# A change to a kernel

A Trainium2 kernel in Tile. Each change is traced through the code before it is run; then its result is given, and at the end why.

## The inputs

From the reference program:

~~~python
D_MODEL = 1024
BATCH = 1
SEQ = 512
DEPTH = 1
D_MIX = 2 * D_MODEL
D_ML = D_MIX // 2
N_ML_HEADS = 4
ML_HEAD_DIM = D_ML // N_ML_HEADS
QK_CONV = 4
ML_CHUNK = 128
D_CV = D_MIX - D_ML
CV_KERNEL = 31
N_IN = 2 * D_ML + D_ML + D_ML + 2 * N_ML_HEADS + 2 * D_CV
D_FF = ((8 * D_MODEL // 3 + 127) // 128) * 128
FFN_KERNEL = 3
N_MOD = 6
EPS = 1e-6
kernel_name = "hymba_style_mlstm_conformer_convffn_block"
_drawn_inputs = setup_inputs
def setup_inputs(seed: int = 0) -> dict:
    key = jax.random.key(seed)
    ks = jax.random.split(key, 24)
    def nrm(k, shape, scale):
        return jax.random.normal(k, shape, jnp.float32) * scale
    def gain(k, shape):
        return 1.0 + nrm(k, shape, 0.05)
    Ly = DEPTH
    fbias = jnp.linspace(3.0, 6.0, N_ML_HEADS, dtype=jnp.float32)[None, :] + nrm(ks[9], (Ly, N_ML_HEADS), 0.1)
    return {
        "x": nrm(ks[0], (BATCH, SEQ, D_MODEL), 1.0),
        "c": nrm(ks[1], (BATCH, D_MODEL), 1.0),
        "ada_w": nrm(ks[2], (Ly, D_MODEL, N_MOD * D_MODEL), 0.5 * D_MODEL ** -0.5),
        "ada_b": nrm(ks[3], (Ly, N_MOD * D_MODEL), 0.02),
        "mix_pre_g": gain(ks[4], (Ly, D_MODEL)),
        "mix_post_g": gain(ks[5], (Ly, D_MODEL)),
        "w_in": nrm(ks[6], (Ly, D_MODEL, N_IN), D_MODEL ** -0.5),
        "qk_conv_w": nrm(ks[7], (Ly, QK_CONV, 2 * D_ML), QK_CONV ** -0.5),
        "qk_conv_b": nrm(ks[8], (Ly, 2 * D_ML), 0.02),
        "igate_b": nrm(ks[10], (Ly, N_ML_HEADS), 0.1),
        "fgate_b": fbias,
        "ml_norm_g": gain(ks[11], (Ly, D_ML)),
        "cv_dw_w": nrm(ks[12], (Ly, CV_KERNEL, D_CV), CV_KERNEL ** -0.5),
        "cv_dw_b": nrm(ks[13], (Ly, D_CV), 0.02),
        "cv_ln_g": gain(ks[14], (Ly, D_CV)),
        "cv_ln_b": nrm(ks[15], (Ly, D_CV), 0.02),
        "w_out": nrm(ks[16], (Ly, D_MIX, D_MODEL), D_MIX ** -0.5),
        "ffn_pre_g": gain(ks[17], (Ly, D_MODEL)),
        "ffn_post_g": gain(ks[18], (Ly, D_MODEL)),
        "ffn_up": nrm(ks[19], (Ly, D_MODEL, 2 * D_FF), D_MODEL ** -0.5),
        "ffn_conv_w": nrm(ks[20], (Ly, FFN_KERNEL, 2 * D_FF), FFN_KERNEL ** -0.5),
        "ffn_conv_b": nrm(ks[21], (Ly, 2 * D_FF), 0.02),
        "ffn_down": nrm(ks[22], (Ly, D_FF, D_MODEL), D_FF ** -0.5),
    }
def setup_inputs(seed=0):
    import zlib
    import numpy as np
    out = dict(_drawn_inputs(seed))
    spreads = {}
    factors = {'mix_pre_g': 3.764,
     'mix_post_g': 3.507,
     'qk_conv_b': 64.0,
     'igate_b': 200.0,
     'ml_norm_g': 5.96,
     'cv_dw_b': 6.54,
     'cv_ln_g': 4.35,
     'cv_ln_b': 22.314,
     'ffn_pre_g': 3.004,
     'ffn_post_g': 3.99,
     'ffn_conv_b': 7.391}
    for name, (base, spread) in spreads.items():
        noise = np.random.default_rng([zlib.crc32(name.encode()), seed]).standard_normal(out[name].shape)
        drawn = base * np.exp(spread * noise) if base else spread * noise
        out[name] = __import__('jax').numpy.asarray(drawn.astype(out[name].dtype))
    for name, factor in factors.items():
        out[name] = (out[name] * factor).astype(out[name].dtype)
    return out
~~~

## The kernel

This version passes the check below.

~~~python
from contextlib import ExitStack
import numpy as np
import concourse.bass as bass
import concourse.tile as tile
from concourse import mybir
from concourse._compat import with_exitstack
from concourse.masks import make_identity
F32 = mybir.dt.float32
F32R = mybir.dt.float32r
BF16 = mybir.dt.bfloat16
AF = mybir.ActivationFunctionType
ALU = mybir.AluOpType
PSUM = bass.MemoryType.PSUM
P = 128
D = 1024
T = 512
KT = D // P
NT = T // P
H = 4
DH = 256
DFF = 2816
NF = DFF // P
CK = 31
EPS = 1e-6
SLOTS = 67
ADAS = 6
WSLOTS = 20
RAWS = 2
VEC = {}
_n = 0
for _name, _w in [
    ("ada_b", 48), ("mix_pre_g", 8), ("mix_post_g", 8), ("ffn_pre_g", 8), ("ffn_post_g", 8),
    ("ml_norm_g", 8), ("cv_dw_b", 8), ("cv_ln_g", 8), ("cv_ln_b", 8), ("qk_conv_b", 16),
    ("ffn_conv_b", 44), ("qk_conv_w", 64), ("cv_dw_w", 248), ("ffn_conv_w", 132), ("gate_b", 32),
]:
    VEC[_name] = (_n, _n + _w)
    _n += _w
NVEC = _n
@with_exitstack
def decoder_layer(ctx, tc, xT, c, adaT, vecs, w_glu, w_qko, w_v, w_g, w_out, w_up, w_down, out):
    nc = tc.nc
    V, S, G, PE = nc.vector, nc.scalar, nc.gpsimd, nc.tensor
    const = ctx.enter_context(tc.tile_pool(name="const", bufs=1))
    slots = ctx.enter_context(tc.tile_pool(name="slots", bufs=SLOTS))
    wpool = ctx.enter_context(tc.tile_pool(name="wpool", bufs=WSLOTS))
    raws = ctx.enter_context(tc.tile_pool(name="raws", bufs=RAWS))
    adas = ctx.enter_context(tc.tile_pool(name="adas", bufs=ADAS))
    small = ctx.enter_context(tc.tile_pool(name="small", bufs=6))
    psum = ctx.enter_context(tc.tile_pool(name="psum", bufs=1, space=PSUM))
    def slot(name, dt=F32):
        return slots.tile([P, T], dt, tag="t", name=name)
    def mmbank(name):
        return psum.tile([P, T], F32, tag="mm", bufs=4, name=name)
    def atbank(name):
        return psum.tile([P, T], F32, tag="at", bufs=2, name=name)
    def cvbank(name):
        return psum.tile([P, T], F32, tag="cv", bufs=2, name=name)
    ident = const.tile([P, P], F32, name="ident")
    make_identity(nc, ident)
    ones = const.tile([P, P], F32, name="ones")
    V.memset(ones, 1.0)
    tri = const.tile([P, P], F32, name="tri")
    G.affine_select(out=tri, in_=ones, pattern=[[1, P]], compare_op=ALU.is_ge, fill=0.0, base=0, channel_multiplier=-1)
    cmask = const.tile([P, P], F32, name="cmask")
    V.memset(cmask, 0.0)
    G.affine_select(out=cmask, in_=cmask, pattern=[[1, P]], compare_op=ALU.is_ge, fill=1e30, base=0, channel_multiplier=-1)
    zero = const.tile([P, 1], F32, name="zero")
    V.memset(zero, 0.0)
    mhalf = const.tile([P, NT], F32, name="mhalf")
    V.memset(mhalf, -0.5)
    ones_r = const.tile([P, 2], F32R, name="ones_r")
    V.tensor_copy(ones_r, ones[:, :2])
    vec = const.tile([P, NVEC], F32, name="vec")
    cb = const.tile([P, D], F32, name="cb")
    xt = [slot(f"x{j}") for j in range(KT)]
    for j in range(KT):
        nc.sync.dma_start(xt[j], xT[:, j, :])
    nc.sync.dma_start(cb, c.partition_broadcast(P))
    nc.sync.dma_start(vec, vecs)
    wg = const.tile([P, KT * 2 * H], F32, name="wg")
    nc.sync.dma_start(wg, w_g)
    def vcol(name, i):
        a = VEC[name][0] + i
        return vec[:, a : a + 1]
    def vcols(name, i, n):
        a = VEC[name][0] + i
        return vec[:, a : a + n]
    S.activation(cb, cb, AF.Silu)
    mod = const.tile([P, 48], F32, name="mod")
    def ada_pair(idx, engines):
        part = small.tile([P, 4], F32, tag="adap", name=f"adap{idx}")
        for i in range(4):
            r = adas.tile([P, T], F32, tag="ada", name=f"ada{idx}_{i}")
            nc.sync.dma_start(r, adaT[idx][:, i * T : (i + 1) * T])
            cc = cb[:, (i % 2) * T : (i % 2 + 1) * T]
            if engines[i // 2] == "v":
                junk = small.tile([P, T], BF16, tag="junk", bufs=1, name=f"junk{idx}_{i}")
                V.scalar_tensor_tensor(out=junk, in0=r, scalar=1.0, in1=cc, op0=ALU.mult, op1=ALU.mult, accum_out=part[:, i : i + 1])
            else:
                G.tensor_tensor(out=r, in0=r, in1=cc, op=ALU.mult)
                S.activation(r, r, AF.Copy, accum_out=part[:, i : i + 1])
        for i in range(2):
            k = 2 * idx + i
            V.scalar_tensor_tensor(out=mod[:, k : k + 1], in0=part[:, 2 * i : 2 * i + 1], scalar=part[:, 2 * i + 1 : 2 * i + 2],
                                   in1=vcol("ada_b", k), op0=ALU.add, op1=ALU.add)
    gs2 = const.tile([P, KT], F32, name="gs2")
    gp1 = const.tile([P, KT], F32, name="gp1")
    gp2 = const.tile([P, KT], F32, name="gp2")
    def w_split(src, name, pool=None, tag="w"):
        n = src.shape[1]
        pool = pool or wpool
        hi = pool.tile([P, T], F32R, tag=tag, name=f"{name}h")
        lo = pool.tile([P, T], F32R, tag=tag, name=f"{name}l")
        S.activation(hi[:, :n], src, AF.Copy)
        G.tensor_tensor(out=lo[:, :n], in0=src, in1=hi[:, :n].bitcast(F32), op=ALU.subtract)
        return hi, lo
    def w_load(view, name, pool=None, tag="w"):
        n = view.shape[1]
        r = raws.tile([P, 2048], F32, tag="raw", name=name)
        nc.sync.dma_start(r[:, :n], view)
        return [w_split(r[:, a : min(a + T, n)], f"{name}_{a}", pool, tag) for a in range(0, n, T)]
    def blk(pieces, b):
        hi, lo = pieces[b // 4]
        a = (b % 4) * P
        return hi[:, a : a + P], lo[:, a : a + P]
    def mm3(ps, a, b, start, stop):
        PE.matmul(ps, a[0], b[0], start=start, stop=False)
        PE.matmul(ps, a[0], b[1], start=False, stop=False)
        PE.matmul(ps, a[1], b[0], start=False, stop=stop)
    def colsum(acc, n, name):
        ps = atbank(name)
        for i in range(n // P):
            PE.matmul(ps[:, i : i + 1], acc[:, i * P : (i + 1) * P], ones[:, :1], start=True, stop=True)
        return ps
    def bcast(col, n, name):
        ps = atbank(name)
        for i in range(n // P):
            PE.matmul(ps[:, i * P : (i + 1) * P], col[:, i : i + 1].to_broadcast([P, P]), ident, start=True, stop=True)
        return ps
    def rms_bcast(ps, n, scale, name):
        m = n // P
        t = small.tile([P, NT], F32, tag="rt", name=f"{name}_t")
        V.tensor_scalar(out=t[:, :m], in0=ps[:, :m], scalar1=scale, scalar2=EPS, op0=ALU.mult, op1=ALU.add)
        r = small.tile([P, NT], F32, tag="rr", name=f"{name}_r")
        G.tensor_tensor(out=r[:, :m], in0=t[:, :m], in1=mhalf[:, :m], op=ALU.pow)
        return bcast(r, n, f"{name}_b")
    def rms_factor(acc, n, scale, name):
        return rms_bcast(colsum(acc, n, f"{name}_s"), n, scale, name)
    xs = atbank("rx_s")
    for j in range(KT):
        sq = slot(f"xsq{j}")
        S.activation(sq, xt[j], AF.Square)
        for tt in range(NT):
            PE.matmul(xs[:, tt : tt + 1], sq[:, tt * P : (tt + 1) * P], ones[:, :1], start=j == 0 and tt == 0, stop=j == KT - 1,
                      skip_group_check=True)
    rps = rms_bcast(xs, T, 1.0 / D, "rx")
    rb = slot("rb")
    S.activation(rb, rps, AF.Copy)
    u = [None] * KT
    def make_u(j, src, n, gs, sh, rb, hi, lo, name):
        t = slots.tile([P, T], F32, tag="t", name=f"{name}t")[:, :n]
        V.scalar_tensor_tensor(out=t, in0=src, scalar=gs, in1=rb, op0=ALU.mult, op1=ALU.mult)
        S.activation(hi, t, AF.Identity, bias=sh)
        V.scalar_tensor_tensor(out=lo, in0=t, scalar=sh, in1=hi.bitcast(F32), op0=ALU.add, op1=ALU.subtract)
    glu_ps = {}
    G0 = 8
    glu_w = {}
    def glu_weights(i):
        glu_w[i] = w_load(w_glu[i], f"wglu{i}", *((slots, "t") if i < G0 // 2 else ()))
    for j in range(KT):
        ada_pair(j, "vv")
        t1 = small.tile([P, 1], F32, tag="t1", name=f"t1_{j}")
        V.tensor_scalar(out=t1, in0=mod[:, 2 * j : 2 * j + 1], scalar1=1.0, scalar2=vcol("mix_pre_g", j), op0=ALU.add, op1=ALU.mult)
        hi, lo = slot(f"uh{j}", F32R), slot(f"ul{j}", F32R)
        make_u(j, xt[j], T, t1, mod[:, 2 * j + 1 : 2 * j + 2], rb, hi, lo, f"u{j}")
        u[j] = (hi, lo)
        if j in (0, 1, 2, 4):
            glu_weights(len(glu_w))
    tiles0 = []
    for i in range(G0):
        bank = mmbank(f"glu{i}") if i < 4 else cvbank(f"glu{i}") if i < 6 else atbank(f"glu{i}")
        tiles0.append((bank, i // 2, i % 2))
    for k in range(KT):
        for ps, pr, half in tiles0:
            mm3(ps, blk(glu_w[pr], half * KT + k), u[k], k == 0, k == KT - 1)
    for ps, pr, half in tiles0:
        glu_ps[pr, half] = ps
    cvx = [None] * KT
    def glu_gate(i):
        t = slot(f"gt{i}")
        S.activation(t, glu_ps[i, 1], AF.Tanh, scale=0.5)
        V.scalar_tensor_tensor(out=t, in0=t, scalar=1.0, in1=glu_ps[i, 0], op0=ALU.add, op1=ALU.mult)
        cvx[i] = t
    def proj(ps, pieces, off):
        for k in range(KT):
            mm3(ps, blk(pieces, off + k), u[k], k == 0, k == KT - 1)
    for i in range(G0 // 2):
        glu_gate(i)
    wgh, wgl = w_split(wg, "wg")
    gps = atbank("gates")
    for k in range(KT):
        gs = slice(k * 2 * H, (k + 1) * 2 * H)
        mm3(gps[: 2 * H, :], (wgh[:, gs], wgl[:, gs]), u[k], k == 0, k == KT - 1)
    grow = slot("grow")[: 2 * H, :]
    S.activation(grow, gps[: 2 * H, :], AF.Copy)
    gtp = atbank("gatesT")
    gv = gtp[:, : NT * 2 * H].rearrange("p (t g) -> p t g", t=NT)
    for tt in range(NT):
        PE.transpose(gv[:, tt, :], grow[:, tt * P : (tt + 1) * P], ident[: 2 * H, : 2 * H])
    gz = const.tile([P, NT, 2 * H], F32, name="gz")
    V.tensor_tensor(out=gz, in0=gv, in1=vcols("gate_b", 0, NT * 2 * H).rearrange("p (t g) -> p t g", t=NT), op=ALU.add)
    def g16(name):
        return const.tile([P, NT, H], F32, name=name)
    fpre = gz[:, :, H : 2 * H]
    fa, fe, fu, fl, fr, lf = (g16(f"g_{i}") for i in ("fa", "fe", "fu", "fl", "fr", "lf"))
    S.activation(fa, fpre, AF.Abs)
    S.activation(fe, fa, AF.Exp, scale=-1.0)
    V.tensor_scalar(out=fu, in0=fe, scalar1=1.0, scalar2=None, op0=ALU.add)
    S.activation(fl, fu, AF.Ln)
    V.reciprocal(fr, fu)
    V.scalar_tensor_tensor(out=fa, in0=fu, scalar=-1.0, in1=fe, op0=ALU.add, op1=ALU.subtract)
    V.tensor_tensor(out=fr, in0=fr, in1=fa, op=ALU.mult)
    V.tensor_tensor(out=fl, in0=fl, in1=fr, op=ALU.subtract)
    V.scalar_tensor_tensor(out=lf, in0=fpre, scalar=0.0, in1=fl, op0=ALU.min, op1=ALU.subtract)
    fps = atbank("fcum")
    fv = fps[:, : NT * H].rearrange("p (t h) -> p t h", t=NT)
    for tt in range(NT):
        for cc in range(tt + 1):
            PE.matmul(fv[:, tt, :], tri if cc == tt else ones, lf[:, cc, :], start=cc == 0, stop=cc == tt)
    Fc, ga = g16("Fc"), g16("ga")
    V.tensor_copy(Fc, fv)
    V.tensor_tensor(out=ga, in0=gz[:, :, :H], in1=Fc, op=ALU.subtract)
    aps = atbank("aT")
    for tt in range(NT):
        PE.matmul(aps[:H, tt * P : (tt + 1) * P], ga[:, tt, :], ident, start=True, stop=True)
    Mr = const.tile([H, T], F32, name="Mr")
    V.tensor_tensor_scan(out=Mr, data0=aps[:H, :], data1=zero[:H, :].to_broadcast([H, T]), initial=0.0, op0=ALU.max, op1=ALU.max)
    mps = atbank("mtok")
    mv = mps[:, : NT * H].rearrange("p (t h) -> p t h", t=NT)
    for tt in range(NT):
        PE.matmul(mv[:, tt, :], Mr[:, tt * P : (tt + 1) * P], ident[:H, :H], start=True, stop=True)
    em = g16("em")
    V.tensor_tensor(out=em, in0=Fc, in1=mv, op=ALU.add)
    S.activation(em, em, AF.Exp, scale=-1.0)
    OFF = [0, 512, 896, 1152]
    NS = [T - cc * P for cc in range(NT)]
    PLACE = [(0, 0), (1, 0), (2, 0), (1, 384)]
    def head_tiles(name, dt):
        three = [slots.tile([P, T], dt, tag="t", name=f"{name}{i}") for i in range(3)]
        return [three[s][:, a : a + n] for (s, a), n in zip(PLACE, NS)]
    E = [None] * H
    def make_E(h):
        mb = atbank(f"Mb{h}")
        PE.matmul(mb, ident[:H, h : h + 1].to_broadcast([H, P]), Mr, start=True, stop=True)
        md = slot(f"Md{h}")
        V.tensor_tensor(out=md.rearrange("p (t m) -> p t m", t=NT), in0=mb.rearrange("p (t m) -> p t m", t=NT),
                        in1=cmask[:, None, :].to_broadcast([P, NT, P]), op=ALU.add)
        E[h] = head_tiles(f"E{h}", F32)
        for cc in range(NT):
            b = ga[:, cc, h : h + 1]
            S.activation(E[h][cc][:, :P], md[:, cc * P : (cc + 1) * P], AF.Exp, bias=b, scale=-1.0)
            if cc < NT - 1:
                S.activation(E[h][cc][:, P:], mb[:, (cc + 1) * P :], AF.Exp, bias=b, scale=-1.0)
    make_E(0)
    make_E(1)
    for i in range(G0 // 2, KT):
        glu_weights(i)
        ada_pair(4 + i, "gg")
        for half in range(2):
            ps = mmbank(f"glu{i}_{half}")
            proj(ps, glu_w[i], half * KT)
            glu_ps[i, half] = ps
        glu_gate(i)
    cvw = const.tile([P, CK * KT], F32, name="cvw")
    V.tensor_scalar(out=cvw, in0=vcols("cv_dw_w", 0, CK * KT), scalar1=0.5, scalar2=None, op0=ALU.mult)
    vh = [[None] * 2 for _ in range(H)]
    def make_v(hf):
        wv = []
        for q in range(2):
            wv += w_load(w_v[2 * hf + q], f"wv{hf}_{q}")
        for h in (2 * hf, 2 * hf + 1):
            for pr in range(2):
                vh[h][pr] = (slot(f"vh{h}_{pr}", F32R), slot(f"vl{h}_{pr}", F32R))
        banks = [mmbank(f"v{hf}_{tt}") for tt in range(NT)]
        for k in range(KT):
            for tt, ps in enumerate(banks):
                ts = slice(tt * P, (tt + 1) * P)
                mm3(ps, (u[k][0][:, ts], u[k][1][:, ts]), wv[k], k == 0, k == KT - 1)
        for tt, ps in enumerate(banks):
            for hh in range(2):
                hi, lo = (x[:, (tt % 2) * DH : (tt % 2 + 1) * DH] for x in vh[2 * hf + hh][tt // 2])
                src = ps[:, hh * DH : (hh + 1) * DH]
                S.activation(hi, src, AF.Copy)
                V.tensor_tensor(out=lo, in0=src, in1=hi.bitcast(F32), op=ALU.subtract)
    def conv4(ps, i, name):
        t = slot(f"{name}c")
        w = lambda tap: vcol("qk_conv_w", tap * 16 + i)
        S.activation(t, ps, AF.Identity, bias=vcol("qk_conv_b", i), scale=w(3))
        for d in range(1, 4):
            V.scalar_tensor_tensor(out=t[:, d:], in0=ps[:, : T - d], scalar=w(3 - d), in1=t[:, d:], op0=ALU.mult, op1=ALU.add)
        S.activation(t, t, AF.Silu)
        hi, lo = slot(f"{name}h", F32R), slot(f"{name}l", F32R)
        S.activation(hi, t, AF.Copy)
        V.tensor_tensor(out=lo, in0=t, in1=hi.bitcast(F32), op=ALU.subtract)
        return hi, lo
    ghalf = const.tile([P, KT], F32, name="ghalf")
    V.tensor_scalar(out=ghalf, in0=vcols("ml_norm_g", 0, KT), scalar1=0.5, scalar2=None, op0=ALU.mult)
    hy = [None] * (2 * KT)
    heads = {}
    def head_load(h):
        pieces = []
        for part in range(3):
            pieces += w_load(w_qko[3 * h + part], f"wqko{h}_{part}")
            if h and part:
                ada_pair(11 + 2 * h + part, "gg")
        heads[h] = (pieces, [], [], [])
    def head_proj(h, i):
        pieces, qs, ks, so = heads[h]
        ps = mmbank(f"qko{h}_{i}")
        proj(ps, pieces, i * KT)
        e = 2 * h + i % 2
        if i < 2:
            qs.append(conv4(ps, e, f"q{h}_{i}"))
        elif i < 4:
            ks.append(conv4(ps, 8 + e, f"k{h}_{i}"))
        else:
            t = slot(f"so{h}_{i}")
            S.activation(t, ps, AF.Tanh, scale=0.5)
            so.append(t)
    def attention(h):
        _, qs, ks, so = heads[h]
        ph, pl = head_tiles(f"ph{h}", F32R), head_tiles(f"pl{h}", F32R)
        for cc in range(NT):
            n = NS[cc]
            sp = atbank(f"s{h}_{cc}")
            for d in range(2):
                kk = tuple(x[:, cc * P : (cc + 1) * P] for x in ks[d])
                qq = tuple(x[:, cc * P :] for x in qs[d])
                mm3(sp[:, :n], kk, qq, d == 0, d == 1)
            pf = slots.tile([P, T], F32, tag="t", name=f"p{h}_{cc}")[:, :n]
            V.scalar_tensor_tensor(out=pf, in0=sp[:, :n], scalar=DH**-0.5, in1=E[h][cc], op0=ALU.mult, op1=ALU.mult)
            S.activation(ph[cc], pf, AF.Copy)
            V.tensor_tensor(out=pl[cc], in0=pf, in1=ph[cc].bitcast(F32), op=ALU.subtract)
            if cc % 2:
                yield
        ssq = small.tile([P, NT], F32, tag="ssq", name=f"ssq{h}")
        dm = small.tile([P, NT], F32, tag="dm", name=f"dm{h}")
        hn = [slot(f"hn{h}_{i}") for i in range(2)]
        for tt in range(NT):
            o = atbank(f"o{h}_{tt}")
            for cc in range(tt + 1):
                a = (tt - cc) * P
                lh, ll = ph[cc][:, a : a + P], pl[cc][:, a : a + P]
                vhi, vlo = (x[:, (cc % 2) * DH : (cc % 2 + 1) * DH] for x in vh[h][cc // 2])
                num, den = o[:, :DH], o[:, DH : DH + 2]
                last = cc == tt
                PE.matmul(num, lh, vhi, start=cc == 0, stop=False, skip_group_check=True)
                PE.matmul(num, lh, vlo, start=False, stop=False, skip_group_check=True)
                PE.matmul(den, lh, ones_r, start=False, stop=False, skip_group_check=True)
                PE.matmul(num, ll, vhi, start=False, stop=last, skip_group_check=True)
                PE.matmul(den, ll, ones_r, start=False, stop=last, skip_group_check=True)
            junk = small.tile([P, DH], F32, tag="junk2", bufs=2, name=f"junko{h}_{tt}")
            hv = hn[tt // 2][:, (tt % 2) * DH : (tt % 2 + 1) * DH]
            S.activation(junk, o[:, :DH], AF.Square, accum_out=ssq[:, tt : tt + 1])
            S.activation(dm[:, tt : tt + 1], o[:, DH : DH + 1], AF.Abs)
            S.activation(hv, o[:, :DH], AF.Copy)
            if tt in (1, 2):
                yield
        rd = small.tile([P, NT], F32, tag="rd", name=f"rd{h}")
        fac = small.tile([P, NT], F32, tag="fac", name=f"fac{h}")
        V.tensor_tensor(out=dm, in0=dm, in1=em[:, :, h], op=ALU.max)
        V.reciprocal(rd, dm)
        V.tensor_tensor(out=ssq, in0=ssq, in1=rd, op=ALU.mult)
        V.tensor_tensor(out=ssq, in0=ssq, in1=rd, op=ALU.mult)
        V.tensor_scalar(out=ssq, in0=ssq, scalar1=1.0 / DH, scalar2=EPS, op0=ALU.mult, op1=ALU.add)
        G.tensor_tensor(out=fac, in0=ssq, in1=mhalf, op=ALU.pow)
        V.tensor_tensor(out=fac, in0=fac, in1=rd, op=ALU.mult)
        for tt in range(NT):
            hv = hn[tt // 2][:, (tt % 2) * DH : (tt % 2 + 1) * DH]
            V.tensor_scalar(out=hv, in0=hv, scalar1=fac[:, tt : tt + 1], scalar2=None, op0=ALU.mult)
        yield
        for e in range(2):
            tp = atbank(f"hT{h}_{e}")
            for tt in range(NT):
                src = hn[tt // 2][:, (tt % 2) * DH + e * P : (tt % 2) * DH + (e + 1) * P]
                PE.transpose(tp[:, tt * P : (tt + 1) * P], src, ident)
            t = so[e]
            V.scalar_tensor_tensor(out=t, in0=t, scalar=1.0, in1=tp, op0=ALU.add, op1=ALU.mult)
            hi, lo = slot(f"hh{h}_{e}", F32R), slot(f"hl{h}_{e}", F32R)
            g = ghalf[:, 2 * h + e : 2 * h + e + 1]
            S.activation(hi, t, AF.Copy, scale=g)
            V.scalar_tensor_tensor(out=lo, in0=t, scalar=g, in1=hi.bitcast(F32), op0=ALU.mult, op1=ALU.subtract)
            hy[2 * h + e] = (hi, lo)
    make_v(0)
    ada_pair(12, "gg")
    head_load(0)
    for i in range(6):
        head_proj(0, i)
    for h in range(H - 1):
        head_load(h + 1)
        steps = attention(h)
        next(steps)
        for i in range(6):
            head_proj(h + 1, i)
            next(steps, None)
        if h == 0:
            make_E(2)
            make_E(3)
            make_v(1)
            ada_pair(13, "gg")
    ys = [None] * KT
    ysum = const.tile([P, T], F32, name="ysum")
    for j in range(KT):
        cp = cvbank(f"cv{j}")
        w = lambda tap: cvw[:, tap * KT + j : tap * KT + j + 1]
        S.activation(cp, cvx[j], AF.Identity, bias=vcol("cv_dw_b", j), scale=w(CK - 1))
        for d in range(1, CK):
            V.scalar_tensor_tensor(out=cp[:, d:], in0=cvx[j][:, : T - d], scalar=w(CK - 1 - d), in1=cp[:, d:], op0=ALU.mult, op1=ALU.add)
        y = cvx[j]
        S.activation(y, cp, AF.Copy)
        if j:
            G.tensor_tensor(out=ysum, in0=ys[0] if j == 1 else ysum, in1=y, op=ALU.add)
        ys[j] = y
    cs = colsum(ysum, T, "ymean")
    nm = small.tile([P, NT], F32, tag="rt", name="nm")
    V.tensor_scalar(out=nm, in0=cs[:, :NT], scalar1=-1.0 / D, scalar2=None, op0=ALU.mult)
    mb = bcast(nm, T, "ymb")
    dsum = slot("dsum")
    prev = None
    for j in range(KT):
        V.tensor_tensor(out=ys[j], in0=ys[j], in1=mb, op=ALU.add)
        sq = slot(f"ysq{j}")
        S.activation(sq, ys[j], AF.Square)
        if j:
            G.tensor_tensor(out=dsum, in0=prev if j == 1 else dsum, in1=sq, op=ALU.add)
        prev = sq
    yb = rms_factor(dsum, T, 1.0 / D, "ry")
    for j in range(KT):
        V.tensor_tensor(out=ys[j], in0=ys[j], in1=yb, op=ALU.mult)
        S.activation(ys[j], ys[j], AF.Silu, bias=vcol("cv_ln_b", j), scale=vcol("cv_ln_g", j))
        hi, lo = slot(f"yh{j}", F32R), slot(f"yl{j}", F32R)
        S.activation(hi, ys[j], AF.Copy)
        V.tensor_tensor(out=lo, in0=ys[j], in1=hi.bitcast(F32), op=ALU.subtract)
        hy[KT + j] = (hi, lo)
    V.tensor_tensor(out=gp1, in0=mod[:, 16:24], in1=vcols("mix_post_g", 0, KT), op=ALU.mult)
    for j in range(KT):
        V.tensor_scalar(out=gs2[:, j : j + 1], in0=mod[:, 24 + 2 * j : 25 + 2 * j], scalar1=1.0,
                        scalar2=vcol("ffn_pre_g", j), op0=ALU.add, op1=ALU.mult)
    HALVES = [slice(0, 256), slice(256, 512)]
    FULL = 5
    mg = [slot(f"mg{j}") for j in range(KT)]
    macc = slot("macc")
    x1acc = slot("x1acc")
    order = [*range(KT, 2 * KT), *range(KT)]
    def mix_evac(ps, n, j, ts, gp, dst, acc, name):
        S.activation(dst[j][:, ts], ps[:, :n], AF.Identity, scale=gp[:, j : j + 1])
        sq = slots.tile([P, T], F32, tag="t", name=f"{name}sq")[:, :n]
        S.activation(sq, ps[:, :n], AF.Square)
        return sq
    def add_to(acc, ts, sq, first):
        if first:
            V.tensor_copy(acc[:, ts], sq)
        else:
            V.tensor_tensor(out=acc[:, ts], in0=acc[:, ts], in1=sq, op=ALU.add)
    wo = {}
    steps = attention(H - 1)
    next(steps)
    for j in range(FULL):
        wo[j] = w_load(w_out[j], f"wo{j}")
        ps = mmbank(f"mix{j}")
        for n_, k in enumerate(order):
            if n_ % 3 == 0:
                next(steps, None)
            mm3(ps, blk(wo[j], k), hy[k], n_ == 0, n_ == 2 * KT - 1)
        sq = mix_evac(ps, T, j, slice(0, T), gp1, mg, macc, f"mix{j}")
        add_to(macc, slice(0, T), sq, j == 0)
    for j in range(FULL, KT):
        wo[j] = w_load(w_out[j], f"wo{j}", slots, "t")
    x1 = [slot(f"x1_{j}") for j in range(KT)]
    for j in range(KT):
        nc.sync.dma_start(x1[j], xT[:, j, :])
    for hf, ts in enumerate(HALVES):
        for j in range(FULL, KT):
            ps = mmbank(f"mix{j}_{hf}")
            for n_, k in enumerate(order):
                mm3(ps[:, :256], blk(wo[j], k), tuple(z[:, ts] for z in hy[k]), n_ == 0, n_ == 2 * KT - 1)
            sq = mix_evac(ps, 256, j, ts, gp1, mg, macc, f"mix{j}_{hf}")
            add_to(macc, ts, sq, False)
    u2 = [(slot(f"u2h{j}", F32R), slot(f"u2l{j}", F32R)) for j in range(KT)]
    for hf, ts in enumerate(HALVES):
        rb = rms_factor(macc[:, ts], 256, 1.0 / D, f"rm{hf}")
        for j in range(KT):
            V.tensor_tensor(out=mg[j][:, ts], in0=mg[j][:, ts], in1=rb[:, :256], op=ALU.mult)
            (V if j % 2 else G).tensor_tensor(out=x1[j][:, ts], in0=x1[j][:, ts], in1=mg[j][:, ts], op=ALU.add)
            sq = slots.tile([P, T], F32, tag="t", name=f"x1sq{j}_{hf}")[:, :256]
            S.activation(sq, x1[j][:, ts], AF.Square)
            add_to(x1acc, ts, sq, j == 0)
        rb = rms_factor(x1acc[:, ts], 256, 1.0 / D, f"rf{hf}")
        for j in range(KT):
            make_u(j, x1[j][:, ts], 256, gs2[:, j : j + 1], mod[:, 25 + 2 * j : 26 + 2 * j], rb[:, :256],
                   u2[j][0][:, ts], u2[j][1][:, ts], f"u2_{j}_{hf}")
    up_w = {}
    early = []
    for i in range(2):
        up_w[i] = w_load(w_up[i], f"wup{i}", slots, "t")
        for half in range(2):
            early.append((mmbank(f"up{i}_{half}"), i, half))
    for ts in HALVES:
        for k in range(KT):
            for ps, i, half in early:
                mm3(ps[:, ts], blk(up_w[i], half * KT + k), tuple(z[:, ts] for z in u2[k]), k == 0, k == KT - 1)
    def conv3(ps, i, name):
        t = slot(f"{name}c")
        w = lambda tap: vcol("ffn_conv_w", tap * 44 + i)
        S.activation(t, ps, AF.Identity, bias=vcol("ffn_conv_b", i), scale=w(2))
        for d in range(1, 3):
            V.scalar_tensor_tensor(out=t[:, d:], in0=ps[:, : T - d], scalar=w(2 - d), in1=t[:, d:], op0=ALU.mult, op1=ALU.add)
        return t
    f = []
    for i in range(NF):
        if i < 2:
            pa, pg = early[2 * i][0], early[2 * i + 1][0]
        else:
            pieces = w_load(w_up[i], f"wup{i}")
            both = []
            for half in range(2):
                ps = mmbank(f"up{i}_{half}")
                for k in range(KT):
                    mm3(ps, blk(pieces, half * KT + k), u2[k], k == 0, k == KT - 1)
                both.append(ps)
            pa, pg = both
        a = conv3(pa, i, f"fa{i}")
        g = conv3(pg, NF + i, f"fg{i}")
        S.activation(g, g, AF.Silu)
        V.tensor_tensor(out=a, in0=a, in1=g, op=ALU.mult)
        hi, lo = slot(f"fh{i}", F32R), slot(f"fl{i}", F32R)
        S.activation(hi, a, AF.Copy)
        V.tensor_tensor(out=lo, in0=a, in1=hi.bitcast(F32), op=ALU.subtract)
        f.append((hi, lo))
    for idx in range(20, 24):
        ada_pair(idx, "gg")
    V.tensor_tensor(out=gp2, in0=mod[:, 40:48], in1=vcols("ffn_post_g", 0, KT), op=ALU.mult)
    fg = [slot(f"fo{j}") for j in range(KT)]
    facc = slot("facc")
    pieces = []
    DFULL = 6
    def down_blk(j, k):
        b = j * NF + k
        while len(pieces) * 4 <= b:
            n = len(pieces) // 4
            r = raws.tile([P, 2048], F32, tag="raw", name=f"wd{n}")
            nc.sync.dma_start(r, w_down[n])
            for a in range(4):
                q = 4 * n + a
                where = (slots, "t") if q == DFULL * NF // 4 else (wpool, "w")
                pieces.append(w_split(r[:, a * T : (a + 1) * T], f"wd{q}", *where))
        return blk(pieces, b)
    for j in range(DFULL):
        ps = mmbank(f"dn{j}")
        for k in range(NF):
            mm3(ps, down_blk(j, k), f[k], k == 0, k == NF - 1)
        sq = mix_evac(ps, T, j, slice(0, T), gp2, fg, facc, f"dn{j}")
        add_to(facc, slice(0, T), sq, j == 0)
    for hf, ts in enumerate(HALVES):
        for j in range(DFULL, KT):
            ps = mmbank(f"dn{j}_{hf}")
            for k in range(NF):
                mm3(ps[:, :256], down_blk(j, k), tuple(z[:, ts] for z in f[k]), k == 0, k == NF - 1)
            sq = mix_evac(ps, 256, j, ts, gp2, fg, facc, f"dn{j}_{hf}")
            add_to(facc, ts, sq, False)
        rb = rms_factor(facc[:, ts], 256, 1.0 / D, f"ro{hf}")
        for j in range(KT):
            V.tensor_tensor(out=fg[j][:, ts], in0=fg[j][:, ts], in1=rb[:, :256], op=ALU.mult)
            (V if j % 2 else G).tensor_tensor(out=fg[j][:, ts], in0=fg[j][:, ts], in1=x1[j][:, ts], op=ALU.add)
            nc.sync.dma_start(out[:, j, ts], fg[j][:, ts])
def _layout(i):
    f = lambda n: np.asarray(i[n])
    c_ = np.ascontiguousarray
    w_in = f("w_in")[0]
    def cols(w, n0):
        return w[:, n0 : n0 + P].reshape(-1, P, P).transpose(1, 0, 2)
    def tiles(w, starts, per):
        blocks = [cols(w, s).reshape(P, -1) for s in starts]
        return c_(np.stack([np.concatenate(blocks[a : a + per], 1) for a in range(0, len(blocks), per)]))
    vec = lambda v: v.reshape(-1, P).T
    taps = lambda w: np.concatenate([vec(r) for r in w], 1)
    gate_b = np.concatenate([f("igate_b")[0], f("fgate_b")[0]])
    ada_order = [b * KT + j for j in range(KT) for b in (1, 0)] + [2 * KT + j for j in range(KT)]
    ada_order += [b * KT + j for j in range(KT) for b in (4, 3)] + [5 * KT + j for j in range(KT)]
    adaT = f("ada_w")[0].T.reshape(48, P, D)[ada_order]
    vecs = {
        "ada_b": vec(f("ada_b")[0])[:, ada_order],
        "gate_b": np.broadcast_to(np.tile(gate_b, NT), (P, NT * 2 * H)),
        "qk_conv_w": taps(f("qk_conv_w")[0]), "cv_dw_w": taps(f("cv_dw_w")[0]), "ffn_conv_w": taps(f("ffn_conv_w")[0]),
    }
    parts = [vecs[n] if n in vecs else vec(f(n)[0]) for n in VEC]
    qko = [(base + h * DH + e * P) for h in range(H) for base in (0, D, 3 * D) for e in range(2)]
    a0 = 4 * D + 2 * H
    wd = f("ffn_down")[0]
    down = np.concatenate([cols(wd, j * P).reshape(P, -1) for j in range(KT)], 1)
    return {
        "xT": c_(f("x")[0].T.reshape(KT, P, T).transpose(1, 0, 2)),
        "c": c_(f("c")[0]),
        "adaT": c_(adaT.reshape(24, 2, P, D).transpose(0, 2, 1, 3).reshape(24, P, 2 * D)),
        "vecs": c_(np.concatenate(parts, 1)),
        "w_glu": tiles(w_in, [a0 + b * D + j * P for j in range(KT) for b in range(2)], 2),
        "w_qko": tiles(w_in, qko, 2),
        "w_v": c_(w_in[:, 2 * D : 3 * D].reshape(2, 4, P, 2, T).transpose(3, 0, 2, 1, 4).reshape(4, P, 4 * T)),
        "w_g": c_(w_in[:, 4 * D : a0].reshape(KT, P, 2 * H).transpose(1, 0, 2).reshape(P, -1)),
        "w_out": tiles(f("w_out")[0], [j * P for j in range(KT)], 1),
        "w_up": tiles(f("ffn_up")[0], [b * DFF + j * P for j in range(NF) for b in range(2)], 2),
        "w_down": c_(down.reshape(P, 11, 2048).transpose(1, 0, 2)),
    }
def kernel(**inputs):
    import concourse.bacc as bacc
    from concourse.bass_utils import run_bass_kernel_spmd
    nc = bacc.Bacc("TRN2", target_bir_lowering=False, num_devices=1, dynamic_dma_scratch_size=1024)
    arrays, args = {}, []
    for name, a in _layout(inputs).items():
        arrays[f"in_{name}"] = a
        args.append(nc.dram_tensor(f"in_{name}", a.shape, mybir.dt.from_np(a.dtype), kind="ExternalInput").ap())
    out = nc.dram_tensor("out", (P, KT, T), F32, kind="ExternalOutput").ap()
    with tile.TileContext(nc) as tc:
        with tc.manual_schedule(engines={mybir.EngineType.SP}):
            decoder_layer(tc, *args, out)
    r = run_bass_kernel_spmd(nc, [arrays], core_ids=[0])
    got = r.results[0]["out"]
    return np.ascontiguousarray(got.transpose(2, 1, 0).reshape(1, T, D))
~~~

## The check

Each version is built for the chip and then run in the instruction-level simulator with its race detector on. The run must end, and the outputs must be finite and agree with the reference within bounds. A version can fail by a data race, a semaphore race, a deadlock, NaN or inf, wrong values, a read of memory that it has not written, or a refusal by the build. The simulator fills memory that was never written with NaN and refuses most reads of bytes that still belong to an earlier tile. Tile gives a tile its slot at its first write; tiles of one tag take their slots in the order in which the code first writes them, while other ready work may be reordered; a deadlock over slots is found when the kernel is built.

## Change 1, to the kernel above

~~~diff
--- before.py
+++ after.py
@@ -50,11 +50,11 @@
     def slot(name, dt=F32):
         return slots.tile([P, T], dt, tag="t", name=name)
     def mmbank(name):
-        return psum.tile([P, T], F32, tag="mm", bufs=4, name=name)
+        return psum.tile([P, T], F32, tag="mm", bufs=3, name=name)
     def atbank(name):
         return psum.tile([P, T], F32, tag="at", bufs=2, name=name)
     def cvbank(name):
-        return psum.tile([P, T], F32, tag="cv", bufs=2, name=name)
+        return psum.tile([P, T], F32, tag="cv", bufs=3, name=name)
     ident = const.tile([P, P], F32, name="ident")
     make_identity(nc, ident)
     ones = const.tile([P, P], F32, name="ones")
@@ -178,7 +178,7 @@
             glu_weights(len(glu_w))
     tiles0 = []
     for i in range(G0):
-        bank = mmbank(f"glu{i}") if i < 4 else cvbank(f"glu{i}") if i < 6 else atbank(f"glu{i}")
+        bank = mmbank(f"glu{i}") if i < 3 else cvbank(f"glu{i}") if i < 6 else atbank(f"glu{i}")
         tiles0.append((bank, i // 2, i % 2))
     for k in range(KT):
         for ps, pr, half in tiles0:
@@ -265,7 +265,7 @@
     make_E(1)
     for i in range(G0 // 2, KT):
         glu_weights(i)
-        ada_pair(4 + i, "gg")
+        ada_pair(4 + i, "vv" if i < 6 else "gg")
         for half in range(2):
             ps = mmbank(f"glu{i}_{half}")
             proj(ps, glu_w[i], half * KT)
@@ -281,7 +281,7 @@
         for h in (2 * hf, 2 * hf + 1):
             for pr in range(2):
                 vh[h][pr] = (slot(f"vh{h}_{pr}", F32R), slot(f"vl{h}_{pr}", F32R))
-        banks = [mmbank(f"v{hf}_{tt}") for tt in range(NT)]
+        banks = [(mmbank if tt < 3 else atbank)(f"v{hf}_{tt}") for tt in range(NT)]
         for k in range(KT):
             for tt, ps in enumerate(banks):
                 ts = slice(tt * P, (tt + 1) * P)
@@ -504,7 +504,7 @@
     for i in range(2):
         up_w[i] = w_load(w_up[i], f"wup{i}", slots, "t")
         for half in range(2):
-            early.append((mmbank(f"up{i}_{half}"), i, half))
+            early.append(((cvbank if i else mmbank)(f"up{i}_{half}"), i, half))
     for ts in HALVES:
         for k in range(KT):
             for ps, i, half in early:
~~~

### Trace

1. The hunks, in order.
- `mmbank`: tag "mm" goes from 4 PSUM slots to 3.
- `cvbank`: tag "cv" goes from 2 slots to 3.
- `tiles0`: glu0-2 on "mm", glu3-5 on "cv", glu6-7 on "at".
- `ada_pair(4 + i, ...)`: idx 8 and 9 take the "v" path; touches tags "junk", "adap", "ada".
- `make_v`: banks 0-2 on "mm", bank 3 on "at".
- `early`: up0_* on "mm", up1_* on "cv".

2. PSUM total. Each tile is [128, 512] fp32, 2 KiB per partition, one bank. 3 + 2 + 3 = 8 banks, which is the 8 that the Trainium skill, "PSUM — Partial Sum Buffer", gives.

3. `tiles0`. The loop `for k ... for ps, pr, half in tiles0` needs eight banks live at k=0. mm: glu0, 1, 2; cv: glu3, 4, 5; at: glu6, 7. Are the two "at" slots free? `xs` (rx_s) is last read by the `tensor_scalar` in `rms_bcast`; `rps` by `S.activation(rb, rps, AF.Copy)`. Neither waits on a glu matmul. `glu_ps[pr, half]` is keyed by `i // 2, i % 2`, so pair 1 = glu2 (mm) and glu3 (cv), read by `glu_gate(1)` under the same names.

4. Second GLU loop, i=4..7. Two mm banks per trip, both released by `glu_gate(i)`. glu4_0, glu4_1 take the slots of glu0, glu1; glu5_0 takes the slot of glu2; glu7_1 waits on a gate of an earlier trip. A trip needs two of three slots.

5. `ada_pair(8, "vv")`, `ada_pair(9, "vv")`. Are all four `part` columns written? `engines[i // 2]` is "v" for i=0..3, each writing `accum_out=part[:, i : i + 1]`. Operands `r`, `cc` are SBUF, partition 0 start, on VectorE. `junk` has one slot and no reader, so each write follows the previous one. The VectorE neighbours of `ada_pair(8)` are the `md` add of `make_E(1)` before and `glu_gate(4)` after. The dropped GpSimd multiply and ScalarE copy wrote only `r` and `part`; `r` is now released by the VectorE read.

6. `make_v(0)`. k is the outer loop, so four banks are live: v0_0..2 on mm, v0_3 on at. Last "at" tiles: Mb0, Mb1, read inside `make_E`, earlier in program order. mm holders glu6_1, glu7_0, glu7_1 are released by gates 6 and 7. Evacuation of bank 3, `S.activation(hi, src, AF.Copy)` then the VectorE subtract, releases "at" before `s0_0` and `s0_1`.

7. `make_v(1)`, after h=0. Is `attention(0)` holding an "at" slot? Yields: cc=1, cc=3, tt=1, tt=2, after the scaling: five. `next` is called 1 + 6 times; the sixth call runs hT0_0, hT0_1 to the end. Both are read by the `scalar_tensor_tensor` on `so[e]`. Then Mb2, Mb3, then v1_3, which needs Mb2 released. Mb2's readers write `md` and E[2] in tag "t"; these come before the `vh` tiles in write order and need nothing from `make_v(1)`. mm holders qko1_3..5 are released by `conv4` and the Tanh.

8. Single-bank users of mm. `head_proj` takes one bank per call. `mix{j}`: j=0 calls `next` at n_=0, 3, 6, 9, 12, 15. One `next` was spent before, so n_=0, 3, 6, 9 reach yields 2-5 and n_=12 finishes the generator, writing hy[6], hy[7] before n_=14, 15 read them; attention uses only "at". `mix{j}_{hf}` and `dn*` are each evacuated by `mix_evac` straight after their group.

9. Conv loop on cv. cv0..2 take the slots of glu3..5, long released; each cv{j} is released by `S.activation(y, cp, AF.Copy)`. v1_3 is not on cv, so no conv tile that runs early blocks it.

10. `early`. Four live banks: up0_0, up0_1 on mm (2 of 3), up1_0, up1_1 on cv (2 of 3, cv5..7 released before hy[8..15] exist). Do stale written-bits from earlier use of cv matter? Half 0 starts with `start=True` at k=0, clearing the bank's bits and overwriting columns 0:256. Half 1's start clears bits again but not data, after half 0's group has ended, since matmuls complete in program order (the Trainium skill, "TensorE: Matmul & The Clock Gate"). All 512 columns are written before `conv3` reads.

11. FFN loop. i=2: up2_0 takes the third mm slot; up2_1 waits on `conv3(pa, 0)`, earlier in program order. i=3 needs up0_1 and up2_0 released; i=21 likewise needs up19_1 and up20_0 released. Does the delay form a cycle with tag "t" or "w"? `conv3` tiles are written in program order, and each depends only on banks of its own trip. wup{i} pieces, 8 of 20 "w" slots, free after trip i's matmuls.

12. Weighing. Every place that holds four or more banks at once was redistributed, and each new slot wait points to an instruction earlier in program order. The riskiest new access is v1_3 on "at", closed by the sixth `next` draining `attention(0)` and by `make_E(2)` reading Mb2 first. The remaining risk is a slot cycle from reordered work at build. The forecast is a pass.

Verdict before the run: it passes the check (chance of passing: 85 in 100).

### Result

The version deadlocked.

~~~text
DeadlockException: Deadlock detected!
Tile x1_5_4091 (needed by I-4099, InstDMACopy from kernel.py::481) is waiting for a slot of tag 't' of pool 'slots' (bufs=67); all of that tag's slots are held by hh0_0_1989, hh0_1_1999, hh1_0_2639, hh1_1_2649, hh2_0_3082, hh2_1_3092, hh3_0_3718, hh3_1_3728, hl0_0_1990, hl0_1_2000, hl1_0_2640, hl1_1_2650, hl2_0_3083, hl2_1_3093, hl3_0_3719, hl3_1_3729, macc_3518, mg0_3510, mg1_3511, mg2_3512, mg3_3513, mg4_3514, wo5_0h_4034, wo5_0l_4035, wo5_1024h_4042, wo5_1024l_4043, wo5_1536h_4046, wo5_1536l_4047, wo5_512h_4038, wo5_512l_4039, wo6_0h_4052, wo6_0l_4053, wo6_1024h_4060, wo6_1024l_4061, wo6_15 [cut]
Tile mix5_1_4261 (needed by I-4262, InstMatmult from kernel.py::127) is waiting for a slot of tag 'mm' of pool 'psum' (bufs=3); all of that tag's slots are held by mix5_0_4102, mix6_0_4155, mix7_0_4208.
If the tiles on a line above must be live at the same time, raise bufs= for their tag or give some of them another tag.
  line 623, in kernel: with tile.TileContext(nc) as tc:
~~~

## Trying a fix

`x1_5` needs a "t" slot. The holder list is cut after `wo6_15`; the likely 67 are `hh`/`hl` 16, `yh`/`yl` 16, `macc` and `mg0`-`mg4` 6, `wo5`-`wo7` 24, and `x1_0`-`x1_4` 5. `mix5_0`, `mix6_0` and `mix7_0` hold all three "mm" banks. Their `mix_evac` first writes `mg5`, which stands behind `x1_5`-`x1_7` in write order. The `wo5` slots are released only after `mix5_1` reads them, but `mix5_1` waits for an "mm" bank. The old fourth bank broke this cycle; `bufs=3` in `mmbank` closes it. A repair must give the second half a bank before the first half's evacuation. Tag "cv" has three free there. The `dn{j}_{hf}` loop opens only two tiles per half, with no such write-order block.

~~~diff
--- before.py
+++ after.py
@@ -482,5 +482,5 @@
     for hf, ts in enumerate(HALVES):
         for j in range(FULL, KT):
-            ps = mmbank(f"mix{j}_{hf}")
+            ps = (cvbank if hf else mmbank)(f"mix{j}_{hf}")
             for n_, k in enumerate(order):
                 mm3(ps[:, :256], blk(wo[j], k), tuple(z[:, ts] for z in hy[k]), n_ == 0, n_ == 2 * KT - 1)
~~~

`mix5_1`-`mix7_1` now follow `cv5`-`cv7`, whose copies precede `hy[8..15]`. `mix5_1` can finish and free eight `wo5` slots: three serve `x1_5`-`x1_7`, leaving five for `mg5` and the evacuations. The new demand on "cv" is three of three banks, and `up1_0`, `up1_1` then wait for those evacuations, which need nothing from them. PSUM stays at eight banks. A later "t" cycle in the FFN is the remaining risk; at trip 20 the count reaches 67 but releases continue. Chance of passing: 91 in 100.

The patched version passed the check.

The run confirms that moving `mix{j}_1` to "cv" ends the deadlock, but it was not run on a chip and tested no other hunk alone. The patch cures the fault and keeps the change; it gives up the free "cv" banks for `up1_0` and `up1_1`. One overstatement: "A repair must give the second half a bank before the first half's evacuation". First-writing `x1` after these loops would also leave room for that evacuation.

## Why change 1 failed

The deciding rule, from the check's description, is that tiles of one tag are first written in code order. So a bank is not free once its matmuls end: its evacuation may wait behind earlier first writes in another tag.

In the kernel before the change, the fourth "mm" bank let the second half's first group run without any evacuation of the first half. That group is the last reader of eight "t" pieces, and their release served the pending loads and the evacuation after them.

With three banks, that group waits for an evacuation of the first half, and the evacuation waits for slots that the group frees.

On a chip. The build stops while the instructions are being ordered, so no program exists and nothing reaches a chip.

The trace in hindsight. Step 8 went wrong: "`mix{j}_{hf}` and `dn*` are each evacuated by `mix_evac` straight after their group." It assumed that the evacuation always finds room, although `mix_evac` first-writes `dst[j]` and `sq` in tag "t". No step counted "t" against `SLOTS = 67` at the `x1` loads; step 11 raised a cycle with "t" only for the FFN loop. The printed code shows that `wo[j]` is read in both `HALVES` passes, so the `wo5` slots are released only after `mix5_1` reads them.

Step 12 is therefore false in "Every place that holds four or more banks at once was redistributed". Its test, "each new slot wait points to an instruction earlier in program order", was too weak: an earlier evacuation can itself wait on the later matmul through another tag. The patched version gives the second pass banks of tag "cv".

To carry over. When `bufs` of a PSUM tag is lowered, check at each user whether the evacuation first-writes a tile of an SBUF tag, and count that tag's live tiles there. If the tag is full, find which matmul frees it and whether that matmul needs one more bank.
